# A change to a kernel

A Trainium2 kernel in Tile. Each change is traced through the code before it is run; then its result is given, and at the end why.

## The inputs

From the reference program:

~~~python
D_MODEL = 2048
BATCH = 1
SEQ = 512
DEPTH = 1
DEC_BATCH = 8
DEC_SEQ = 1
PAST_LEN = 2048
PAGE_SIZE = 128
HEAD_DIM = 128
N_MIX_HEADS = D_MODEL // HEAD_DIM
SB_HEADS = N_MIX_HEADS // 2
GDN_HEADS = N_MIX_HEADS - SB_HEADS
SB_WIDTH = SB_HEADS * HEAD_DIM
GDN_WIDTH = GDN_HEADS * HEAD_DIM
MIX_WIDTH = SB_WIDTH + GDN_WIDTH
SB_BLOCK = 128
SB_SCALE = HEAD_DIM ** -0.5
SB_LOGIT_BIAS_INIT = -8.0
GDN_CONV = 4
GDN_CONV_CH = 3 * GDN_WIDTH
GDN_CHUNK = 64
D_FF = ((8 * D_MODEL // 3 + 127) // 128) * 128
FFN_CONV = 3
PLE_DIM = 256
EPS = 1e-6
O_SB_Q = 0
O_SB_K = O_SB_Q + SB_WIDTH
O_SB_V = O_SB_K + SB_WIDTH
O_GDN_QKV = O_SB_V + SB_WIDTH
O_GDN_Z = O_GDN_QKV + GDN_CONV_CH
O_GDN_A = O_GDN_Z + GDN_WIDTH
O_GDN_B = O_GDN_A + GDN_HEADS
IN_COLS = O_GDN_B + GDN_HEADS
kernel_name = 'hymba_stickbreak_gdn_convffn_step'
_first_inputs = setup_inputs
_narrow_inputs = setup_inputs
~~~

The reference program's inputs, by name, type and shape:

~~~text
x_prompt: float32 [1, 512, 2048]
x_sample: float32 [8, 1, 2048]
cache_sb_k: float32 [1, 160, 128, 8, 128]
cache_sb_v: float32 [1, 160, 128, 8, 128]
page_table: int32 [8, 16]
state_gdn_conv: float32 [1, 8, 3, 3072]
state_gdn_rec: float32 [1, 8, 8, 128, 128]
state_ffn_conv: float32 [1, 8, 2, 5504]
p_prompt: float32 [1, 1, 512, 256]
p_sample: float32 [1, 8, 1, 256]
attn_norm: float32 [1, 2048]
w_in: float32 [1, 2048, 7184]
sb_logit_bias: float32 [1, 8]
sb_out_norm: float32 [1, 128]
gdn_conv_w: float32 [1, 4, 3072]
gdn_a_log: float32 [1, 8]
gdn_dt_bias: float32 [1, 8]
gdn_out_norm: float32 [1, 128]
w_out: float32 [1, 2048, 2048]
ffn_norm: float32 [1, 2048]
w_ffn_gate: float32 [1, 2048, 5504]
w_ffn_up: float32 [1, 2048, 5504]
ffn_conv_w: float32 [1, 3, 5504]
w_ffn_down: float32 [1, 5504, 2048]
ple_norm: float32 [1, 2048]
w_ple_gate: float32 [1, 2048, 2048]
w_ple_proj: float32 [1, 256, 2048]
final_norm: float32 [2048]
~~~

## The kernel

This version passes the check below. Parts that the changes do not touch are left out, as marked.

~~~python
import collections
import contextlib
import numpy as np
import concourse.bass as bass
import concourse.tile as tile
from concourse import mybir
F32 = mybir.dt.float32
F32R = mybir.dt.float32r
I32 = mybir.dt.int32
AF = mybir.ActivationFunctionType
ALU = mybir.AluOpType
AX = mybir.AxisListType
PSUM = bass.MemoryType.PSUM
DRAM = bass.MemoryType.DRAM
P = 128
D = 2048
T = 512
B = 8
TOK = T + B
HALF = TOK // 2
H = 8
HD = 128
KC = D // P
FF = 5504
FC = FF // P
FGROUPS = [9, 9, 9, 8, 8]
PAST = 2048
PAGE = 128
NPAGE = PAST // PAGE
DC = 4
NDC = HD // DC
SCALE = HD ** -0.5
EPS = 1e-6
NEG = -1e30
LATE = 30000
WB = (2, 2, 3)
VSPLIT = 4
AFTER = 2
MXB = 7
KK = 9.0
G_Q, G_KT, G_V, G_P, G_S, G_O = 9.0, 2.6, 19.5, 3.2, 3.2, 8.0
S_Z, S_Z2, S_L, S_PI, S_E, S_N = 1.9, 1.95, 11.0, 2.6, 4.5, 3.2
I_L = 3.2
SBC = 5
LSET = ()
IH = 1
EARLY = 3000
PPT = 12
SQ = [4]
PARTS = [[0, 1, 2, 3] + list(range(8, 16)), [4, 5, 6, 7]]
CST = ["ident", "upper", "tri", "carry", "mbias", "seld", "selg", "maskb", "ra", "rb"]
CSTW = [128, 128, 128, 128, 128, 32, 64, 8, 128, 128]
CSTO = {n: sum(CSTW[:i]) for i, n in enumerate(CST)}
VEC = ["attn", "ffn", "ple", "final", "sbn", "gdnn", "sbb", "sbbd", "alog", "dt", "alogp", "dtp", "gcw", "fcw"]
VECW = [16, 16, 16, 16, 1, 1, 8, 2, 8, 8, 1, 1, 96, 129]
VECO = {n: sum(VECW[:i]) for i, n in enumerate(VEC)}
def constants():
    i = np.arange(P)
    c = {}
    c["ident"] = np.eye(P)
    c["upper"] = i[:, None] <= i[None, :]
    c["slow"] = i[:, None] > i[None, :]
    c["tri"] = i[:, None] >= i[None, :]
    bh, r = i // 4, i % 4
    c["carry"] = (bh[:, None] == bh[None, :]) & (r[:, None] < r[None, :])
    c["mbias"] = np.where(i[:, None] < i[None, :], 0.0, NEG)
    s = np.zeros((P, 4, 8))
    s[i, (i // 4) % 4, i // 16] = 1
    c["seld"] = s.reshape(P, 32)
    c["selg"] = (i % 64)[:, None] == np.arange(64)[None, :]
    c["maskb"] = ((i % 64) // 8)[:, None] == np.arange(8)[None, :]
    ra = np.zeros((P, P))
    rb = np.zeros((P, P))
    for o in (0, 16):
        ra[o + i % 8, i] = 1
        rb[o + 8 + i % 8, i] = 1
    c["ra"], c["rb"] = ra, rb
    return np.ascontiguousarray(np.concatenate([np.asarray(c[n], np.float32) for n in CST + ["slow"]], axis=1))
def program(tc, i, o):
    nc = tc.nc
    V, S, G, PE = nc.vector, nc.scalar, nc.gpsimd, nc.tensor
    stack = {"left": [], "right": []}
    def pool(name, bufs, side="left", **kw):
        p = tc.tile_pool(name=name, bufs=bufs, side=side, reuse_waits="tile", **kw)
        e = p.__enter__()
        stack[side].append(p)
        return e
    def close(side="left", n=1):
        for _ in range(n):
            stack[side].pop().__exit__(None, None, None)
    dram = tc.tile_pool(name="scr", bufs=1, space=DRAM)
# ... lines 92 to 98 left out
    def mmt(name):
        return mp.tile([P, 2, 512], F32, name=name, tag="mm")
    def pst(name, tag="ps", bufs=1):
        return ps_pool.tile([P, 512], F32, name=name, tag=tag, bufs=bufs)
    flip = [0]
    def psr(name):
        flip[0] ^= 1
        return pst(name, f"rec{flip[0]}")
    cst = cp.tile([P, sum(CSTW)], F32, name="cst")
    vec = cp.tile([P, sum(VECW)], F32, name="vec")
    eps = cp.tile([P, 1], F32, name="eps")
    epsq = cp.tile([P, 1], F32, name="epsq")
    zero = cp.tile([P, 1], F32, name="zero")
    warm = cp.tile([P, 1], F32, name="warm")
    ones = cp.tile([P, P], F32, name="ones")
    slowr = cp.tile([P, P], F32R, name="slowr")
    def C(n):
        return ones if n == "ones" else cst[:, CSTO[n]:CSTO[n] + CSTW[CST.index(n)]]
    def VC(n, k=0, w=1):
        return vec[:, VECO[n] + k:VECO[n] + k + w]
    V.memset(eps, EPS)
    V.memset(epsq, 128.0 * EPS)
    V.memset(zero, 0.0)
    V.memset(ones, 1.0)
    def pv(t):
        return t[:, :, 0:256]
    def sv(t):
        return t[:, :, 256:260]
    def two(t):
        return t.rearrange("p (a c) -> p a c", a=2)
    def n4(t):
        return t.rearrange("p (n c) -> p n c", n=4)
    def q260(t):
        return t.rearrange("p (a c) -> p a c", a=2)
    class later:
        def __init__(self, by):
            self.by = by
        def __enter__(self):
            tc.cur_priority = tc.cur_priority + self.by
        def __exit__(self, *a):
            tc.cur_priority = tc.cur_priority - self.by
    def act_tiles(k):
        hi = ap_.tile([P, TOK], F32R, name=f"ah{k}")
        lo = ap_.tile([P, TOK], F32R, name=f"al{k}")
        return hi, lo
    def split_scaled(src, w, hi, lo):
        S.activation(hi, src, AF.Copy, scale=w)
        V.scalar_tensor_tensor(lo, src, w, hi.bitcast(F32), op0=ALU.mult, op1=ALU.subtract)
    def split(src, hi, lo):
        S.copy(hi, src)
        V.tensor_tensor(lo, src, hi.bitcast(F32), op=ALU.subtract)
    lanes = {}
    clock = [0.0]
    last_mm = [None]
    def spawn(lane, chain):
        lanes.setdefault(lane, [0.0, collections.deque()])[1].append(chain)
    def advance(lane):
        try:
            lane[0] = clock[0] + next(lane[1][0])
        except StopIteration:
            lane[1].popleft()
    def tick(us):
        clock[0] += us
        for lane in lanes.values():
            while lane[1] and lane[0] <= clock[0]:
                advance(lane)
    def drain(*names):
        for n in names:
            while n in lanes and lanes[n][1]:
                advance(lanes[n])
    def mmq(out, lhsT, rhs, start=True, stop=True):
        with tc.issue_after(last_mm[0]):
            return PE.matmul(out, lhsT=lhsT, rhs=rhs, start=start, stop=stop)
    def trq(out, x):
        with tc.issue_after(last_mm[0]):
            return PE.transpose(out, x, C("ident"))
    def load_logexp():
        return S.add_instruction(mybir.InstLoadActFuncSet(name=nc.get_next_instruction_name(), act_func_set_id=6,
                                                          engine=mybir.EngineType.Activation, ins=[], outs=[]))
    evacs = []
    last_wl = [None]
    def weights(src, n, cols=P, after=None, eng=None, pool=None):
        w = wp.tile([P, 8, P], F32, name="w", bufs=WB[0])[:, :n, :cols]
        wh = (pool or wp).tile([P, 8, P], F32R, name="wh", bufs=4 if pool else WB[1])[:, :n, :cols]
        wl = wp.tile([P, 8, P], F32R, name="wl", bufs=WB[2])[:, :n, :cols]
        nc.sync.dma_start(w, src)
        with contextlib.ExitStack() as st:
            if after is not None:
                st.enter_context(tc.issue_after(after))
            S.copy(wh, w)
        last_wl[0] = (eng or V).tensor_tensor(wl, w, wh.bitcast(F32), op=ALU.subtract).ins
        return wh, wl
    def products(srcs, units, acts, cols=P, eng=None, pool=None):
        pss = [mmt("mm") for _ in srcs]
        nk = len(acts)
        after = evacs[-2] if len(evacs) > 2 else None
        k = 0
        for u in units:
            ws = [weights(src[:, k:k + u], u, cols, after, eng, pool) for src in srcs]
            for kk in range(u):
                for ps, w in zip(pss, ws):
                    mm3(ps[:cols], w[0][:, kk, :], w[1][:, kk, :], acts[k], k == 0, k == nk - 1)
                k += 1
                tick(0.65 * len(pss))
        return pss
    def mm3(ps, wh, wl, act, first, last):
        hi, lo = act
        for n, (a, b) in enumerate(((wh, hi), (wh, lo), (wl, hi))):
            for hf in range(2):
                last_mm[0] = PE.matmul(ps[:, hf, 0:HALF], lhsT=a, rhs=b[:, hf * HALF:(hf + 1) * HALF],
                                       start=(first and n == 0), stop=(last and n == 2)).ins
    def product(src, units, acts, cols=P):
        return products([src], units, acts, cols)[0]
    def add_square(acc, src, first):
        if first:
            S.activation(acc, src, AF.Square)
        else:
            t = tp.tile([P, TOK], F32, name="sqt", bufs=SQ[0])
            S.activation(t, src, AF.Square)
            V.tensor_tensor(acc, acc, t, op=ALU.add)
    def rstd_of(parts, rp):
        v = tp.tile([P, TOK], F32, name="var", bufs=1)
        r = rp.tile([P, TOK], F32, name="rb", bufs=1)
        t = tp.tile([P, TOK], F32, name="sd", bufs=1)
# ... lines 223 to 234 left out
    acc = tp.tile([P, TOK], F32, name="acc", bufs=1)
    ppd = [dp.tile([P, TOK], F32, name=f"ppd{m}") for m in range(KC)]
    p_act = []
    def load_p(k):
        xr = tp.tile([P, TOK], F32, name="pr")
        nc.sync.dma_start(xr, i["p"][k])
        hi = tp.tile([P, TOK], F32R, name=f"ph{k}", bufs=1)
        lo = tp.tile([P, TOK], F32R, name=f"pl{k}", bufs=1)
        split(xr, hi, lo)
        p_act.append((hi, lo))
    xrs, sqs = [], [acc]
    def load_x(n):
        for k in range(len(xrs), len(xrs) + n):
            xr = tp.tile([P, TOK], F32, name=f"xr{k}", bufs=1)
# ... lines 249 to 253 left out
            else:
                t = tp.tile([P, TOK], F32, name=f"sq{k}", bufs=1)
# ... lines 256 to 258 left out
    def w_pp(j, lo=0, hi=8):
        return weights(i["w_pp"][j][:, lo:hi], hi - lo, eng=G if j else V)
    ppts = []
    def project(m, wh, wl, c):
# ... lines 263 to 265 left out
        t = tp.tile([P, TOK], F32, name="ppt", bufs=PPT)
        if m % 2 and m < 12:
            V.tensor_copy(q260(t), ps[:, :, 0:HALF])
        else:
# ... lines 270 to 291 left out
    slow = tp.tile([P, P], F32, name="slow", bufs=1)
# ... lines 293 to 310 left out
    def w_in(m):
        return product(i["w_in"][m], (8, 8), x_act)
# ... lines 313 to 315 left out
    dpool = pool("dec", 1, "right")
    gdnp = pool("gdn", 2, "right")
    tp = gdnp
    hpool = pool("query", 1)
    qs = [dpool.tile([P, 4, B], F32, name=f"qs{g}") for g in range(2)]
    ks = dpool.tile([P, H, B], F32, name="ks")
    vs = dpool.tile([P, H, B], F32, name="vs")
    mix_s = [cp.tile([P, w, B], F32, name=f"mix_s{w}_{j}") for j, w in enumerate((4, 4, 8))]
    mixd = [dp.tile([P, T], F32, name=f"mixd{k}") for k in range(2 * H)]
    pt = dpool.tile([P, 4], I32, name="pt")
    idx = dpool.tile([P, 2, NDC, 4], I32, name="idx")
# ... lines 327 to 331 left out
    def gather(src, g, dc):
        t = dpool.tile([P, 4, DC * PAGE], F32, name="kv", bufs=2)
        for pg in range(4):
            G.indirect_dma_start(out=t[:, pg], out_offset=None, in_=src,
                                 in_offset=bass.IndirectOffsetOnAxis(ap=idx[:, g, dc, pg:pg + 1], axis=0))
        return t.rearrange("p g (d t) -> p g d t", d=DC)
    def pstd(name):
        return pst(name, "dec")
    a2s = [None, None]
    def decode_k(g):
        if True:
            with later(-EARLY):
                qr = dpool.tile([P, P], F32, name="qr")
# ... lines 345 to 348 left out
                qd = dpool.tile([P, P], F32, name="qd")
                S.copy(qd, pq[:, :P])
            a2 = [dpool.tile([P, 4, PAGE], F32, name=f"dacc{j}") for j in range(2)]
# ... lines 352 to 368 left out
            inc = dpool.tile([P, 8 * PAGE], F32, name="inc", tag="junk")[:, :T]
# ... lines 370 to 372 left out
            nb = dpool.tile([P, 1], F32, name="nb")
# ... lines 374 to 378 left out
    def decode_v(g, lo=0, hi=NDC):
        if True:
            if lo == 0:
                ovs[g] = dpool.tile([P, P], F32, name="ov")
            A, ov = a2s[g], ovs[g]
            for dc in range(lo, hi):
                with later(LATE):
                    vt = gather(i["cv"], g, dc)
                    for d in range(DC):
                        junk = n4(dpool.tile([P, 8 * PAGE], F32, name="junk")[:, :4 * PAGE])
# ... lines 389 to 394 left out
            of = dpool.tile([P, 32], F32, name="os")
            S.copy(of, po[:, :32])
            sq = dpool.tile([P, 32], F32, name="sqs")
# ... lines 398 to 403 left out
    OFF = [0, 512, 896, 1152]
    def evac_nat(ps, nat, smp):
        e = S.copy(two(nat), pv(ps))
        evacs.append(e.ins)
        S.copy(smp.rearrange("p (a b) -> p a b", a=2), sv(ps))
        return e
    last_evac = [None]
    qd_ = [dp.tile([P, T], F32, name=f"qd{h}") for h in range(H)]
    def queries(h, ps, q):
        evac_nat(ps, q, qs[h // 4][:, h % 4])
        nc.sync.dma_start(qd_[h], q)
    for h in range(4):
        queries(h, first[h] if h < 2 else w_in(h), hpool.tile([P, T], F32, name="q", bufs=3))
    wab = hpool.tile([P, KC, 16], F32, name="wab")
    nc.sync.dma_start(wab, i["w_ab"])
    wabs = hpool.tile([P, KC, 32], F32R, name="wabs")
# ... lines 420 to 422 left out
    for k in range(KC):
        for j, w in ((0, 32), (1, 16)):
            for hf in range(2):
                PE.matmul(ps[:w, hf, 0:HALF], lhsT=wabs[:, k, 0:w], rhs=x_act[k][j][:, hf * HALF:(hf + 1) * HALF],
                          start=(k + j == 0), stop=(k == KC - 1 and j == 1))
    ab = hpool.tile([P, TOK], F32, name="ab")[:32]
    S.copy(q260(ab), ps[:32, :, 0:HALF])
    abs_ = dpool.tile([32, 8], F32, name="abs")
# ... lines 431 to 435 left out
    abt = dpool.tile([P, 4, 2, 16], F32, name="abt")
    S.copy(abt.rearrange("p n a h -> p (n a h)"), pab[:, :P])
    V.tensor_tensor(abt[:, :, 0], abt[:, :, 0], abt[:, :, 1], op=ALU.add)
    def gates(a_in, b_in, alog, dt, shape, nm):
        g = dpool.tile([P] + shape, F32, name=f"{nm}g")
        be = dpool.tile([P] + shape, F32, name=f"{nm}b")
        t = dpool.tile([P] + shape, F32, name=f"{nm}t")
        ea = dpool.tile([P] + shape, F32, name=f"{nm}e")
# ... lines 444 to 460 left out
    eg = dpool.tile([P, 3, 4, 8], F32, name="eg")
    S.activation(eg.rearrange("p a n h -> p (a n h)"), pg[:, :96], AF.Exp)
    neg = dpool.tile([P, 4, 8], F32, name="neg")
    V.tensor_scalar(neg, eg[:, 0], -1.0, None, op0=ALU.mult)
    decode_k(0)
    close()
    sbp = pool("sb", 1, "right")
    hpool = pool("gdnk", 1)
    ipool = pool("inv", 1)
    ed = [dp.tile([P, T], F32, name=f"ed{h}") for h in range(H)]
    Es = []
    gs = [hpool.tile([P, 4, H], F32R, name=f"gs{j}") for j in range(2)]
    split(gt, *gs)
    def decays(h):
        mgs = []
        for j in range(2):
            mg = hpool.tile([P, T], F32R, name=f"mg{j}")
            if j:
                for n in range(4):
                    S.activation(n4(mg)[:, n], C("upper"), AF.Copy, scale=gs[1].bitcast(F32)[:, n, h:h + 1])
            else:
                V.tensor_tensor(n4(mg), C("upper").unsqueeze(1).broadcast_to([P, 4, P]),
                                gs[0].bitcast(F32)[:, :, h].unsqueeze(2).broadcast_to([P, 4, P]), op=ALU.mult)
            mgs.append(mg)
        yield 3.0
        pd = psr("pd")
        for j in range(2):
            mmq(pd, slowr, mgs[j], j == 0, j == 1)
        E = hpool.tile([P, T], F32, name="E", bufs=3)
        S.activation(E, pd, AF.Exp)
        V.tensor_tensor(n4(E), n4(E), C("upper").unsqueeze(1).broadcast_to([P, 4, P]), op=ALU.mult)
        nc.sync.dma_start(ed[h], E)
        Es.append(E)
    for h in range(2):
        spawn("d", decays(h))
    drain("d")
    ghist = dpool.tile([P, 24, B, 3], F32, name="ghist")
    nc.sync.dma_start(ghist, i["gconv"])
    gcp = dpool.tile([P, 24, 3], F32, name="gcp")
    cs = dpool.tile([P, 3, B, H], F32, name="cs")
    def conv(ps, rs, cw, hist, width, nm):
        hw = width - 1
        cb = tp.tile([P, hw + T + B * width], F32, name=f"cb{nm}")
        samp = cb[:, hw + T:].rearrange("p (b f) -> p b f", f=width)
        G.memset(cb[:, 0:hw], 0.0)
        cur = samp[:, :, hw].rearrange("p (a b) -> p a b", a=2)
        if rs is None:
            evacs.append(S.copy(two(cb[:, hw:hw + T]), pv(ps)).ins)
            S.copy(cur, sv(ps))
        else:
            V.tensor_tensor(two(cb[:, hw:hw + T]), pv(ps), pv(q260(rs)), op=ALU.mult)
            V.tensor_tensor(cur, sv(ps), sv(q260(rs)), op=ALU.mult)
        S.copy(samp[:, :, 0:hw], hist)
        L = T + B * width
        y = tp.tile([P, L], F32, name=f"y{nm}")
        S.activation(y, cb[:, 0:L], AF.Copy, scale=cw[:, 0:1])
        for j in range(1, width):
            V.scalar_tensor_tensor(y, cb[:, j:j + L], cw[:, j:j + 1], y, op0=ALU.mult, op1=ALU.add)
        return cb, samp, y, y[:, T:].rearrange("p (b f) -> p b f", f=width)[:, :, width - 1]
    def gdn_conv(part, h, nm, cpool):
        m = part * H + h
        ps = w_in(24 + m)
        cb, samp, y, ys = conv(ps, None, VC("gcw", 4 * m, 4), ghist[:, m], 4, "g")
        S.copy(gcp[:, m], cb[:, T:T + 3])
        S.copy(ghist[:, m], samp[:, :, 1:4])
        c = cpool.tile([P, T], F32, name=nm, bufs=1 if nm == "gv" else 2)
        S.activation(c, y[:, 0:T], AF.Silu)
        S.activation(cs[:, part, :, h], ys, AF.Silu)
        return c
    def square_sums(c):
        sq = dpool.tile([P, T], F32, name="sqn", tag="sqh")
        S.activation(sq, c, AF.Square)
        pn = pst("pn")
        for n in range(4):
            mmq(pn[:, n:n + 1], sq[:, P * n:P * n + P], C("ones")[:, 0:1])
        return pn[:, 0:4]
    zs = dpool.tile([P, H, B], F32, name="zs")
    kd = [dp.tile([P, T], F32, name=f"kd{h}") for h in range(H)]
    ld = [dp.tile([P, 8, P], F32, name=f"ld{h}") for h in range(H // 2)]
    blk = ipool.tile([P, 32, 32], F32, name="blk", tag="i0")
    ssk = dpool.tile([P, 4, H], F32, name="ssk")
    bk = dpool.tile([P, 4, H], F32, name="bk")
    def k_chain(h, k, t0):
        nc.sync.dma_start(kd[h], k)
        yield max(0.0, t0 + KK - clock[0])
        pk = pst("pk")
        for n in range(4):
            kn = k[:, P * n:P * n + P]
            mmq(pk[:, P * n:P * n + P], kn, kn)
        jk = hpool.tile([P, 4, P], F32, name="jk")
        for n in range(4):
            V.scalar_tensor_tensor(jk[:, n], n4(pk)[:, n], 1.0, C("ident"), op0=ALU.mult, op1=ALU.mult, accum_out=ssk[:, n, h:h + 1])
        V.scalar_tensor_tensor(bk[:, :, h], ssk[:, :, h], EPS, bt[:, :, h], op0=ALU.add, op1=ALU.mult)
        V.reciprocal(bk[:, :, h], bk[:, :, h])
        L = hpool.tile([P, T], F32, name="L", bufs=2)
        for n in range(4):
            V.scalar_tensor_tensor(n4(L)[:, n], n4(pk)[:, n], bk[:, n, h:h + 1], n4(Es[h])[:, n], op0=ALU.mult, op1=ALU.mult)
        lh = ld[h // 2][:, 4 * (h % 2):4 * (h % 2) + 4]
        nc.sync.dma_start(lh, n4(L))
        for j in range(4):
            nc.sync.dma_start(blk[32 * j + 4 * h:32 * j + 4 * h + 4],
                              lh[32 * j:32 * j + 32, :, 32 * j:32 * j + 32].rearrange("s n c -> n s c"))
    for h in range(H):
        if h + 2 < H:
            spawn("d", decays(h + 2))
        spawn("k", k_chain(h, gdn_conv(1, h, "gk", hpool), clock[0]))
    drain("d", "k")
    X = ipool.tile([P, 32, 32], F32, name="X", tag="i1")
    XT = ipool.tile([P, 32, 32], F32, name="XT", tag="i2")
    tb = ipool.tile([P, 256], F32, name="tb", tag="i3")
    G.memset(X, 0.0)
    for r in range(32):
        G.memset(X[:, r, r:r + 1], 1.0)
    for j in range(31):
        nr, ncol = 31 - j, j + 1
# ... lines 576 to 583 left out
    xd = dp.tile([P, 32, 32], F32, name="xd")
    xtd = dp.tile([P, 32, 32], F32, name="xtd")
# ... lines 586 to 590 left out
    for n in range(2):
        M = ipool.tile([P, 2, 8, 64], F32, name=f"mlow{n}")
        zt1 = ipool.tile([P, 8, 128], F32, name=f"zt1{n}")
        TT = ipool.tile([P, 8, P], F32, name=f"TT{n}")
        for t in (M, zt1, TT):
            G.memset(t, 0.0)
        isets.append((M, zt1[:, :, 0:64], zt1[:, :, 64:128], TT))
    def four(nm, f, alloc=None):
        ps = (alloc or pst)(nm)
        for n in range(4):
            f(n4(ps)[:, n], n)
        return ps
    td = [dp.tile([P, 8, P], F32, name=f"td{h}") for h in range(H // 2)]
    def invert(hp):
        M, ZF, T1, TT = isets[hp % 2]
        M32, M64, Z2 = M[:, 0], M[0:64, 1], M[64:128, 1]
        for j in range(4):
            a, b = 32 * j, 32 * j + 32
            src = slice(32 * j + 8 * hp, 32 * j + 8 * hp + 8)
            c = a % 64
            nc.sync.dma_start(T1[a:b, :, c:c + 32], xd[src].rearrange("n r c -> r n c"))
            nc.sync.dma_start(TT[a:b, :, a:b], xtd[src].rearrange("n r c -> r n c"))
        lh = ld[hp]
        for a in (0, 64):
            nc.sync.dma_start(M32[a:a + 32, :, a // 2:a // 2 + 32], lh[a:a + 32, :, a + 32:a + 64])
        nc.sync.dma_start(M64, lh[0:64, :, 64:128])
        def level(nm, lhsT, rhs, w, rows=P):
            ps = pst(nm, "rec1")
            for n in range(8):
                mmq(ps[:rows, w * n:w * n + w], lhsT(n), rhs(n))
            return ps[:, :8 * w].rearrange("p (n c) -> p n c", n=8)
        yield I_L
        pz = level("pz1", lambda n: M32[:, n], lambda n: T1[:, n, 0:32], 32, 64)
        for a in (0, 32):
            V.tensor_copy(ZF[2 * a + 32:2 * a + 64, :, a:a + 32], pz[a:a + 32])
        yield I_L
        pp = level("pp", lambda n: TT[:, n, 0:64], lambda n: ZF[:, n, 0:32], 32, 64)
        V.tensor_scalar(T1[32:64, :, 0:32], pp[32:64], -1.0, None, op0=ALU.mult)
        yield I_L
        pt_ = level("ppt", lambda n: ZF[:, n], lambda n: TT[:, n].rearrange("p (a b c) -> p a b c", a=2, b=2)[:, :, 1], 64, 64)
        for a in (0, 32):
            V.tensor_scalar(TT[2 * a:2 * a + 32, :, 2 * a + 32:2 * a + 64], pt_[a:a + 32, :, a:a + 32], -1.0, None, op0=ALU.mult)
        yield I_L
        pz = level("pz2", lambda n: M64[:, n], lambda n: T1[0:64, n], 64, 64)
        S.copy(Z2, pz[0:64])
        yield I_L
        pq = level("pq2", lambda n: Z2[:, n], lambda n: TT[64:128, n, 64:128], 64, 64)
        V.tensor_scalar(TT[0:64, :, 64:128], pq[0:64], -1.0, None, op0=ALU.mult)
        nc.sync.dma_start(td[hp], TT)
    def gate_z(h):
        pz = w_in(48 + h)
        zt = qpool.tile([P, T], F32, name="zt", bufs=2)
        evacs.append(S.activation(two(zt), pv(pz), AF.Silu).ins)
        S.activation(zs[:, h].rearrange("p (a b) -> p a b", a=2), sv(pz), AF.Silu)
        return zt
    def psb(name):
        flip[0] ^= 1
        return pst(name, ("ps", "rec0")[flip[0]])
    def head_norm(po, w, dst):
        osb = sbp.tile([P, 640], F32, name="osb")[:, :T]
        S.copy(osb, po)
        sq = dpool.tile([P, T], F32, name="sqh")
        S.activation(sq, po, AF.Square)
        yield S_N
        pn = psb("pn")
        mmq(pn, C("ones"), sq)
        S.activation(sq, pn, AF.Ln, bias=eps, scale=1.0 / HD)
        S.activation(sq, sq, AF.Exp, scale=-0.5)
        V.scalar_tensor_tensor(osb, osb, w, sq, op0=ALU.mult, op1=ALU.mult)
        nc.sync.dma_start(dst, osb)
    def sb_head(h):
        qT = sbp.tile([P, T], F32, name="q", bufs=2)
        nc.sync.dma_start(qT, qd_[h])
        ps = w_in(H + h)
        kT = sbp.tile([P, T], F32, name="kT", bufs=2)
        evac_nat(ps, kT, ks[:, h])
        nc.sync.dma_start(o["kp"][h], kT)
        vT = sbp.tile([P, T], F32, name="vT")
        spawn("sb", sb_chain(h, qT, kT, vT, clock[0]))
        ps = w_in(2 * H + h)
        last_evac[0] = evac_nat(ps, vT, vs[:, h])
        nc.sync.dma_start(o["vp"][h], vT)
    def sb_chain(h, qT, kT, vT, t0):
        if h == 4:
            drain("gdn0")
        mb = sbp.tile([P, P], F32, name="mb")
        S.activation(mb, C("mbias"), AF.Identity, bias=VC("sbb", h))
        z = sbp.tile([P, 1280], F32, name="z")
        for j in range(4):
            w = T - P * j
            if j % 2 == 0:
                yield S_Z2 if j else max(0.0, t0 + S_Z - clock[0])
            pz = psb("pz")
            mmq(pz[:, :w], kT[:, P * j:P * j + P], qT[:, P * j:])
            V.scalar_tensor_tensor(z[:, OFF[j]:OFF[j] + P], pz[:, :P], SCALE, mb, op0=ALU.mult, op1=ALU.add)
            if j < 3:
                S.activation(z[:, OFF[j] + P:OFF[j] + w], pz[:, P:w], AF.Identity, bias=VC("sbb", h), scale=SCALE)
        l = sbp.tile([P, 1280], F32, name="l")
        ab = S.activation(l, z, AF.Abs)
        if h in LSET:
            with tc.issue_after(ab.ins):
                ab = load_logexp()
        with tc.issue_after(ab.ins):
            S.activation(l, l, AF.Exp, scale=-1.0)
        S.activation(l, l, AF.Ln, bias=1.0)
        V.scalar_tensor_tensor(l, z, 0.0, l, op0=ALU.max, op1=ALU.add)
        sm = sbp.tile([P, 640], F32, name="sm", tag="osb")
        s1, s0 = sm[:, 0:256], sm[:, 256:640]
        S.copy(s1[:, 0:P], l[:, OFF[2]:OFF[2] + P])
        S.copy(s0[:, 0:P], l[:, OFF[1]:OFF[1] + P])
        V.tensor_tensor(s1[:, P:], l[:, OFF[2] + P:OFF[2] + 256], l[:, OFF[3]:], op=ALU.add)
        V.tensor_tensor(s0[:, P:], l[:, OFF[1] + P:OFF[1] + 384], s1, op=ALU.add)
        rest = [s0, s1, l[:, OFF[3]:]]
        yield max(S_L, t0 + 10.4 + S_Z - clock[0])
        pvt = psb("pvt")
        for j in range(4):
            trq(pvt[:, P * j:P * j + P], vT[:, P * j:P * j + P])
        v = sbp.tile([P, T], F32, name="vtok")
        S.copy(v, pvt)
        for j in (3, 2, 1, 0):
            w = T - P * j
            lj = l[:, OFF[j]:OFF[j] + w]
            if j % 2:
                yield S_PI
            pi = psb("pi")
            mmq(pi[:, :w], C("tri"), lj, True, j == 3)
            if j < 3:
                mmq(pi[:, P:w], C("ones"), rest[j], False, True)
            zj = z[:, OFF[j]:OFF[j] + w]
            V.tensor_tensor(zj, zj, pi[:, :w], op=ALU.subtract)
        S.activation(z, z, AF.Exp)
        yield S_E
        po = psb("po")
        for j in range(4):
            w = T - P * j
            mmq(po[:, P * j:], v[:, P * j:P * j + P], z[:, OFF[j]:OFF[j] + w], j == 0, j == 3)
        yield from head_norm(po, VC("sbn"), mixd[h])
    for h in range(4):
        queries(4 + h, w_in(4 + h), sbp.tile([P, T], F32, name="q", bufs=2))
        sb_head(h)
        if h == 0:
            with tc.issue_after(last_evac[0].ins):
                S.activation(ssk, ssk, AF.Ln, bias=eps)
                S.activation(ssk, ssk, AF.Exp, scale=0.5)
        if h == IH:
            for hp in range(4):
                spawn(f"inv{hp % 2}", invert(hp))
    decode_k(1)
    decode_v(1, 0, VSPLIT)
    drain("inv0", "inv1")
    close()
    qpool = pool("gdnq", 1)
    hpool = pool("gdnh", 1)
    def rsqrt4(pl, x):
        seed = pl.tile([P, 4], I32, name="seed")
        y = pl.tile([P, 4], F32, name="rs")
        t = pl.tile([P, 4], F32, name="rt")
        V.tensor_scalar(seed, x.bitcast(I32), 1, None, op0=ALU.logical_shift_right)
        V.tensor_scalar(seed, seed, -1, 0x5F3759DF, op0=ALU.mult, op1=ALU.add)
        g = seed.bitcast(F32)
        for n in range(3):
            V.tensor_tensor(t, g, g, op=ALU.mult)
            V.scalar_tensor_tensor(t, t, -0.5, x, op0=ALU.mult, op1=ALU.mult)
            V.scalar_tensor_tensor(y, t, 1.5, g, op0=ALU.add, op1=ALU.mult)
            g = y
        return y
    def gdn_head(h):
        q = gdn_conv(0, h, "gq", qpool)
        t0 = clock[0]
        vz = []
        spawn(f"gdn{h % 2}", gdn_chain(h, q, vz, t0))
        vz.append(gdn_conv(2, h, "gv", qpool))
        vz.append(gate_z(h))
    def gdn_chain(h, q, vz, t0):
        k = qpool.tile([P, T], F32, name="krl", bufs=2)
        E = qpool.tile([P, T], F32, name="erl", bufs=2)
        nc.sync.dma_start(k, kd[h])
        nc.sync.dma_start(E, ed[h])
        TT = qpool.tile([P, 4, P], F32, name="trl", bufs=2)
        nc.sync.dma_start(TT, td[h // 2][:, 4 * (h % 2):4 * (h % 2) + 4])
        yield max(4.0, t0 + G_Q - clock[0])
        eq = hpool.tile([P, 4], F32, name="eq", bufs=2)
        V.tensor_scalar(eq, square_sums(q), HD * EPS, HD * EPS * EPS, op0=ALU.mult, op1=ALU.add)
        def sl(t, n):
            return t[:, P * n:P * n + P]
        yield G_KT
        pqk = four("pqk", lambda d, n: mmq(d, sl(k, n), sl(q, n)))
        AT = E
        V.tensor_tensor(AT, pqk, E, op=ALU.mult)
        yield G_KT
        pkt = four("pkt", lambda d, n: trq(d, sl(k, n)))
        kt = hpool.tile([P, 4, P], F32, name="kt", bufs=2)
        V.tensor_tensor(kt, n4(pkt), eg[:, 1, :, h].unsqueeze(2).broadcast_to([P, 4, P]), op=ALU.mult)
        yield max(G_KT, t0 + G_V - clock[0])
        v = vz[0]
        pvt = four("pvt", lambda d, n: trq(d, sl(v, n)))
        vt = hpool.tile([P, 4, P], F32, name="vt", bufs=2)
        V.tensor_tensor(vt, n4(pvt), ssk[:, :, h].unsqueeze(2).broadcast_to([P, 4, P]), op=ALU.mult)
        O = vt
        par = h % 2
        if par == 0:
            drain("sb")
        St = None
        for n in range(4):
            pr = pst("pr", f"rec{par}")
            if n:
                yield G_S
                mmq(pr[:, 0:P], sl(k, n), St)
                mmq(pr[:, P:2 * P], sl(q, n), St)
                R = hpool.tile([P, P], F32, name=f"R{par}")
                V.scalar_tensor_tensor(R, pr[:, 0:P], neg[:, n, h:h + 1], vt[:, n], op0=ALU.mult, op1=ALU.add)
                qS = hpool.tile([P, P], F32, name=f"qS{par}")
                S.activation(qS, pr[:, P:2 * P], AF.Copy, scale=eg[:, 0, n, h:h + 1])
            else:
                R = vt[:, 0]
            yield G_P
            mmq(pr[:, 0:P], TT[:, n], R)
            vn = hpool.tile([P, P], F32, name=f"vn{par}")
            S.activation(vn, pr[:, 0:P], AF.Copy, scale=bk[:, n, h:h + 1])
            yield G_P
            mmq(pr[:, 2 * P:3 * P], kt[:, n], vn)
            mmq(pr[:, 3 * P:4 * P], sl(AT, n), vn)
            S2 = hpool.tile([P, P], F32, name=f"St{par}", bufs=2)
            if n:
                V.scalar_tensor_tensor(S2, St, eg[:, 2, n, h:h + 1], pr[:, 2 * P:3 * P], op0=ALU.mult, op1=ALU.add)
                V.tensor_tensor(O[:, n], pr[:, 3 * P:4 * P], qS, op=ALU.add)
            else:
                V.tensor_copy(S2, pr[:, 2 * P:3 * P])
                V.tensor_copy(O[:, n], pr[:, 3 * P:4 * P])
            St = S2
        nc.sync.dma_start(o["recp"][h], St)
        ss = hpool.tile([P, 4], F32, name="ss")
        jk = hpool.tile([P, P], F32, name=f"R{par}")
        for n in range(4):
            S.activation(jk, O[:, n], AF.Square, accum_out=ss[:, n:n + 1])
        V.scalar_tensor_tensor(ss, ss, 1.0 / HD, eq, op0=ALU.mult, op1=ALU.add)
        rs = rsqrt4(hpool, ss)
        V.tensor_tensor(O, O, rs.unsqueeze(2).broadcast_to([P, 4, P]), op=ALU.mult)
        yield G_O
        zt = vz[1]
        pot = four("pot", lambda d, n: trq(d, O[:, n]), lambda nm: pst(nm, f"rec{par}"))
        mo = zt
        V.scalar_tensor_tensor(mo, pot, VC("gdnn"), zt, op0=ALU.mult, op1=ALU.mult)
        nc.sync.dma_start(mixd[H + h], mo)
    for h in range(H):
        gdn_head(h)
    nc.sync.dma_start(o["gcp"], gcp)
    nc.sync.dma_start(o["gcs"], ghist)
    def delta_decode():
        cf = cs.rearrange("p a b h -> p a (b h)")
        sq = dpool.tile([P, 2, 64], F32, name="sqd")
        S.activation(sq, cf[:, 0:2], AF.Square)
        pn = pstd("pn")
        PE.matmul(pn[:, :128], lhsT=C("ones"), rhs=sq.rearrange("p a c -> p (a c)"), start=True, stop=True)
        S.activation(sq[:, 0], pn[:, 0:64], AF.Ln, bias=epsq, scale=128.0)
        S.activation(sq[:, 1], pn[:, 64:128], AF.Ln, bias=eps, scale=1.0)
        S.activation(sq, sq, AF.Exp, scale=-0.5)
        V.tensor_tensor(cf[:, 0:2], cf[:, 0:2], sq, op=ALU.mult)
        rep = dpool.tile([P, 8 * PAGE], F32, name="rep", tag="junk")[:, :3 * P].rearrange("p (a r c) -> p a r c", a=3, r=2)
        V.tensor_copy(rep, cf.unsqueeze(2).broadcast_to([P, 3, 2, 64]))
        pr = pstd("pr")
        for a in range(3):
            PE.transpose(pr[:, P * a:P * a + P], rep[:, a].rearrange("p r c -> p (r c)"), C("ident"))
        qkv = dpool.tile([P, 3, P], F32, name="qkv")
        S.copy(qkv.rearrange("p a d -> p (a d)"), pr[:, :3 * P])
        qp, kp, vpf = qkv[:, 0], qkv[:, 1], qkv[:, 2]
        vp = dpool.tile([P, 64], F32, name="vp")
        for hf in range(2):
            V.tensor_copy(vp[64 * hf:64 * hf + 64], vpf[64 * hf:64 * hf + 64, 64 * hf:64 * hf + 64])
        pab2 = pstd("pab2")
        abp = dpool.tile([P, 2], F32, name="abp")
        j8 = dpool.tile([P, 8], F32, name="j8")
        for a, nm in enumerate(("ra", "rb")):
            PE.matmul(pab2[:, 8 * a:8 * a + 8], lhsT=C(nm)[:32], rhs=abs_, start=True, stop=True)
        for a in range(2):
            V.scalar_tensor_tensor(j8, pab2[:, 8 * a:8 * a + 8], 1.0, C("maskb"), op0=ALU.mult, op1=ALU.mult,
                                   accum_out=abp[:, a:a + 1])
        gd, bd = gates(abp[:, 0:1], abp[:, 1:2], VC("alogp"), VC("dtp"), [1], "d")
        V.reciprocal(bd, bd)
        egd = dpool.tile([P, 1], F32, name="egd")
        S.activation(egd, gd, AF.Exp)
        def state(c):
            t = dpool.tile([P, 2, 1024], F32, name="st", tag="kv", bufs=2)
            nc.sync.dma_start(t.rearrange("p a c -> p (a c)"), i["rec"][:, c * 2048:c * 2048 + 2048])
            return t
        sqk = dpool.tile([P, 2, 64], F32, name="sqk")
        with later(LATE):
            for c in range(4):
                t = state(c)
                for a in range(2):
                    ch = c * 2 + a
                    s3 = t[:, a].rearrange("p (k v) -> p k v", v=64)
                    for w, vecp in enumerate((qp, kp)):
                        tmp = dpool.tile([P, 8 * PAGE], F32, name="gtmp", tag="junk").rearrange("p (k v) -> p k v", k=16)
                        V.tensor_tensor(tmp, s3, vecp[:, 16 * ch:16 * ch + 16].unsqueeze(2).broadcast_to([P, 16, 64]), op=ALU.mult)
                        part = sqk[:, w] if ch == 0 else dpool.tile([P, 64], F32, name="dpart")
# ... lines 887 to 890 left out
        vnw = dpool.tile([P, 64], F32, name="vnw")
        V.tensor_tensor(vnw, vp, sqk[:, 1], op=ALU.subtract)
        V.tensor_scalar(vnw, vnw, bd, None, op0=ALU.mult)
        qk = dpool.tile([P, 1], F32, name="qk")
        jq = dpool.tile([P, P], F32, name="jq", tag="qr")
        V.scalar_tensor_tensor(jq, qp, 1.0, kp, op0=ALU.mult, op1=ALU.mult, accum_out=qk)
        of = dpool.tile([P, P], F32, name="of", tag="qd")
# ... lines 898 to 903 left out
        og = dpool.tile([P, 64], F32, name="og")
        S.copy(og, po[:, :64])
        sq2 = dpool.tile([P, 64], F32, name="sq2")
# ... lines 907 to 914 left out
    def delta_update(kp, vnw, egd, state):
        for c in range(4):
            t = state(c)
            for a in range(2):
                ch = c * 2 + a
                s3 = t[:, a].rearrange("p (k v) -> p k v", v=64)
                tmp = dpool.tile([P, 8 * PAGE], F32, name="gtmp", tag="junk").rearrange("p (k v) -> p k v", k=16)
                V.tensor_tensor(tmp, kp[:, 16 * ch:16 * ch + 16].unsqueeze(2).broadcast_to([P, 16, 64]),
                                vnw.unsqueeze(1).broadcast_to([P, 16, 64]), op=ALU.mult)
                V.scalar_tensor_tensor(s3, s3, egd, tmp, op0=ALU.mult, op1=ALU.add)
            nc.sync.dma_start(o["recs"][:, c * 2048:c * 2048 + 2048], t.rearrange("p a c -> p (a c)"))
    dd = delta_decode()
    decode_v(1, VSPLIT)
    for h in range(4, H):
        sb_head(h)
        if h == SBC:
            drain("gdn0", "gdn1")
            close(n=2)
            fpool = pool("res", 1)
            mpool = pool("mix", 1)
            NRES = 9
            hres = [fpool.tile([P, TOK], F32, name=f"h{m}") for m in range(NRES)]
    nc.sync.dma_start(o["ks"], ks)
    nc.sync.dma_start(o["vs"], vs)
    for part in range(2):
        mix_act = []
        if part:
            drain("sb")
        for k in PARTS[part]:
            if part:
                xr = tp.tile([P, 547], F32, name="mx", tag="cbg")[:, :TOK]
            else:
                xr = mpool.tile([P, TOK], F32, name="mx", bufs=MXB)
# ... lines 948 to 952 left out
        if part == 0:
            close()
            fpool2 = pool("res2", 1)
            hres += [fpool2.tile([P, TOK], F32, name=f"h{m}") for m in range(NRES, KC)]
        for m in range(KC):
# ... lines 958 to 960 left out
            else:
                xr = tp.tile([P, 544], F32, name="xr", tag="yg")[:, :TOK]
# ... lines 963 to 965 left out
    def norm_act(wname):
        acts = []
        acc = npool.tile([P, TOK], F32, name="acc")
        for k in range(KC):
            hi, lo = act_tiles(k)
            split_scaled(hres[k], VC(wname, k), hi, lo)
            acts.append((hi, lo))
        for k in range(KC):
            add_square(acc, hres[k], k == 0)
        return acts, acc
# ... lines 976 to 981 left out
    fhist = gpool.tile([P, FC, B, 2], F32, name="fhist")
    nc.sync.dma_start(fhist, i["fconv"])
    fcp = gpool.tile([P, FC, 2], F32, name="fcp")
    fcs = gpool.tile([P, FC, B, 2], F32, name="fcs")
    f0 = 0
    for gsz in FGROUPS:
        g_act = []
        for c in range(gsz):
# ... lines 990 to 996 left out
            sl_ = tp.tile([P, TOK], F32, name="sl")
# ... lines 998 to 1002 left out
            hi = gpool.tile([P, TOK], F32R, name=f"gh{c}")
            lo = gpool.tile([P, TOK], F32R, name=f"gl{c}")
# ... lines 1005 to 1018 left out
    accf = gpool.tile([P, TOK], F32, name="accf")
    def ple_gate(m, ps, c, t, pp):
        h = hres[m][:, c]
        wide = len(ps.shape) > 2
        V.tensor_tensor(q260(t) if wide else t, ps, q260(rstd[0]) if wide else rstd[0][:, c], op=ALU.mult)
        sg = S.activation(t, t, AF.Sigmoid)
        V.tensor_tensor(t, t, pp[:, c], op=ALU.mult)
        V.tensor_tensor(h, h, t, op=ALU.add)
        return sg
    def ple_in(m):
        pp = tp.tile([P, TOK], F32, name="pp", bufs=3)
        nc.sync.dma_start(pp, ppd[m])
        return pp
    full = slice(0, TOK)
    for m in range(KC - 2):
# ... lines 1034 to 1036 left out
        ple_gate(m, ps[:, :, 0:HALF], full, tp.tile([P, TOK], F32, name="pg"), ple_in(m))
# ... lines 1038 to 1041 left out
    for m in tail:
        for u in range(2):
            w = wp.tile([P, 8, P], F32, name="w", bufs=WB[0])
            wh = gpool.tile([P, 8, P], F32R, name=f"th{m}_{u}")
            wl = gpool.tile([P, 8, P], F32R, name=f"tl{m}_{u}")
# ... lines 1047 to 1051 left out
    def final_norm(hf, sqs):
# ... lines 1053 to 1057 left out
        v = gpool.tile([P, HALF], F32, name="fv")
        r = gpool.tile([P, HALF], F32, name=f"fr{hf}")
        t = gpool.tile([P, HALF], F32, name="ft")
# ... lines 1061 to 1065 left out
        for m in range(0, KC, 2):
            y = gpool.tile([P, 2, HALF], F32, name="y", bufs=7)
# ... lines 1068 to 1072 left out
    for hf in range(2):
        c = slice(hf * HALF, (hf + 1) * HALF)
        for j, m in enumerate(tail):
            ps = mmt("mm")[:, 0, 0:HALF]
            for k in range(KC):
                if hf and j == 0 and k == 8:
                    final_norm(0, sqs[0])
                wh, wl = wt[m, k // 8]
                hi, lo = g_act[k]
                for n, (a, b) in enumerate(((wh, hi), (wh, lo), (wl, hi))):
                    with tc.issue_after(last_mm[0]):
                        last_mm[0] = PE.matmul(ps, lhsT=a[:, k % 8], rhs=b[:, c], start=(k == 0 and n == 0),
                                               stop=(k == KC - 1 and n == 2)).ins
            sg = ple_gate(m, ps, c, tp.tile([P, TOK], F32, name="pg")[:, 0:HALF], pps[j])
            sq = tp.tile([P, TOK], F32, name="sqt")[:, 0:HALF]
# ... lines 1088 to 1097 left out
def layout(a):
    f = np.ascontiguousarray
    d = {}
    def halves(p, s):
        return f(np.concatenate([p[0][:256], s[:4, 0], p[0][256:], s[4:, 0]], axis=0).T.reshape(-1, P, TOK))
    def wl(w):
        k, m = w.shape
        return f(w.reshape(k // P, P, m // P, P).transpose(2, 1, 0, 3))
# ... lines 1106 to 1135 left out
    v["gdnn"] = a["gdn_out_norm"][0][:, None]
    sb, al, dt = a["sb_logit_bias"][0], a["gdn_a_log"][0], a["gdn_dt_bias"][0]
    v["sbb"] = np.broadcast_to(sb, (P, 8))
    h4 = (i // 4) % 4
    v["sbbd"] = np.stack([sb[h4], sb[4 + h4]], axis=1)
    v["alog"] = np.broadcast_to(al, (P, 8))
    v["dt"] = np.broadcast_to(dt, (P, 8))
# ... lines 1143 to 1148 left out
OUTS = {"y": [KC, P, TOK], "kp": [H, P, T], "vp": [H, P, T], "ks": [P, H, B], "vs": [P, H, B], "gcp": [P, 24, 3],
# ... lines 1150 to 1164 left out
def kernel(**inputs):
# ... lines 1166 to 1170 left out
    for n, a in lay.items():
        arrays[f"in_{n}"] = a
        ins[n] = nc.dram_tensor(f"in_{n}", a.shape, mybir.dt.from_np(a.dtype), kind="ExternalInput").ap()
    for n, s in OUTS.items():
        outs[n] = nc.dram_tensor(f"out_{n}", s, F32, kind="ExternalOutput").ap()
# ... lines 1176 to 1180 left out
~~~

## The check

Each version is built for the chip and then run in the instruction-level simulator with its race detector on. The run must end, and the outputs must be finite and agree with the reference within bounds. A version can fail by a data race, a semaphore race, a deadlock, NaN or inf, wrong values, a read of memory that it has not written, or a refusal by the build. The simulator fills memory that was never written with NaN and refuses most reads of bytes that still belong to an earlier tile. Tile gives a tile its slot at its first write; tiles of one tag take their slots in the order in which the code first writes them, while other ready work may be reordered; a deadlock over slots is found when the kernel is built.

## Change 1, to the kernel above

~~~diff
--- before.py
+++ after.py
@@ -39,7 +39,7 @@
 MXB = 7
 KK = 9.0
 G_Q, G_KT, G_V, G_P, G_S, G_O = 9.0, 2.6, 19.5, 3.2, 3.2, 8.0
-S_Z, S_Z2, S_L, S_PI, S_E, S_N = 1.9, 1.95, 11.0, 2.6, 4.5, 3.2
+S_Z, S_Z2, S_L, S_PI, S_E, S_N = 2.6, 2.6, 11.0, 2.6, 4.5, 3.2
 I_L = 3.2
 SBC = 5
 LSET = ()
@@ -166,6 +166,10 @@
         for n in names:
             while n in lanes and lanes[n][1]:
                 advance(lanes[n])
+    done = set()
+    def until(lane, mark):
+        while mark[1] >= 0 and mark not in done and lane in lanes and lanes[lane][1]:
+            advance(lanes[lane])
     def mmq(out, lhsT, rhs, start=True, stop=True):
         with tc.issue_after(last_mm[0]):
             return PE.matmul(out, lhsT=lhsT, rhs=rhs, start=start, stop=stop)
@@ -523,6 +527,10 @@
         cb, samp, y, ys = conv(ps, None, VC("gcw", 4 * m, 4), ghist[:, m], 4, "g")
         S.copy(gcp[:, m], cb[:, T:T + 3])
         S.copy(ghist[:, m], samp[:, :, 1:4])
+        if nm == "gv":
+            until(f"gdn{(h - 1) % 2}", ("gv", h - 1))
+        if nm == "gq":
+            until(f"gdn{h % 2}", ("end", h - 2))
         c = cpool.tile([P, T], F32, name=nm, bufs=1 if nm == "gv" else 2)
         S.activation(c, y[:, 0:T], AF.Silu)
         S.activation(cs[:, part, :, h], ys, AF.Silu)
@@ -639,6 +647,7 @@
         nc.sync.dma_start(td[hp], TT)
     def gate_z(h):
         pz = w_in(48 + h)
+        until(f"gdn{h % 2}", ("end", h - 2))
         zt = qpool.tile([P, T], F32, name="zt", bufs=2)
         evacs.append(S.activation(two(zt), pv(pz), AF.Silu).ins)
         S.activation(zs[:, h].rearrange("p (a b) -> p a b", a=2), sv(pz), AF.Silu)
@@ -659,12 +668,14 @@
         V.scalar_tensor_tensor(osb, osb, w, sq, op0=ALU.mult, op1=ALU.mult)
         nc.sync.dma_start(dst, osb)
     def sb_head(h):
+        until("sb", ("v", h - 2))
         qT = sbp.tile([P, T], F32, name="q", bufs=2)
         nc.sync.dma_start(qT, qd_[h])
         ps = w_in(H + h)
         kT = sbp.tile([P, T], F32, name="kT", bufs=2)
         evac_nat(ps, kT, ks[:, h])
         nc.sync.dma_start(o["kp"][h], kT)
+        until("sb", ("v", h - 1))
         vT = sbp.tile([P, T], F32, name="vT")
         spawn("sb", sb_chain(h, qT, kT, vT, clock[0]))
         ps = w_in(2 * H + h)
@@ -707,6 +718,7 @@
             trq(pvt[:, P * j:P * j + P], vT[:, P * j:P * j + P])
         v = sbp.tile([P, T], F32, name="vtok")
         S.copy(v, pvt)
+        done.add(("v", h))
         for j in (3, 2, 1, 0):
             w = T - P * j
             lj = l[:, OFF[j]:OFF[j] + w]
@@ -784,6 +796,7 @@
         yield max(G_KT, t0 + G_V - clock[0])
         v = vz[0]
         pvt = four("pvt", lambda d, n: trq(d, sl(v, n)))
+        done.add(("gv", h))
         vt = hpool.tile([P, 4, P], F32, name="vt", bufs=2)
         V.tensor_tensor(vt, n4(pvt), ssk[:, :, h].unsqueeze(2).broadcast_to([P, 4, P]), op=ALU.mult)
         O = vt
@@ -832,6 +845,7 @@
         mo = zt
         V.scalar_tensor_tensor(mo, pot, VC("gdnn"), zt, op0=ALU.mult, op1=ALU.mult)
         nc.sync.dma_start(mixd[H + h], mo)
+        done.add(("end", h))
     for h in range(H):
         gdn_head(h)
     nc.sync.dma_start(o["gcp"], gcp)
~~~

### Trace

1. Hunks, in the diff's order.
 - `S_Z, S_Z2` go from 1.9, 1.95 to 2.6, 2.6. This delays the emission of the `pz` steps and everything after them in `sb_chain`.
 - `done`, `until`: host-side helpers that advance one lane until a mark is set.
 - `gdn_conv`: `until` before the first write of `gv` (1 buffer) and `gq` (2).
 - `gate_z`: `until` before `zt` (2 buffers).
 - `sb_head`: `until` before `q`, `kT` (2 buffers each) and `vT` (1).
 - Marks `("v", h)`, `("gv", h)` and `("end", h)` are added. No shape, engine or operand changes.

2. Does `until` end, and can it re-enter a generator? Its callers are main-line functions, not chains. `("end", h)` is added in the same `next` that raises StopIteration, so the loop stops there. Negative marks skip through `mark[1] >= 0`. A re-entry needs `gdn_chain` at `drain("sb")` while `sb_chain(4)` sits in its `drain("gdn0")`. `gdn_head(7)` and the K product of `sb_head(4)` run before chain 4 is spawned, so chain 6 is about 62 us past its `t0`; its drain point is near 20 us. Closed.

3. Can `until` reach `vz[0]` or `vz[1]` too early? The `gv` call advances the other parity's lane, whose chain h-1 already has both entries. The `gate_z` mark was already met by the `gq` call in the same head, so chain h is not touched. Closed by `until(f"gdn{h % 2}", ("end", h - 2))` in `gdn_conv`.

4. Are the guarded tiles ordered? For `vT`, `until("sb", ("v", h - 1))` emits the four `trq` reads of the old `vT` first. At h = 6, chain 5 is still behind, and the call pushes it past `pvt`. `qT` and `kT` of h-2 are read by the `pz` matmuls, which precede the `v` mark. Closed.

5. What does the delay do to tags that no mark guards? `dpool` has one buffer. `head_norm` writes `sq` (tag `sqh`), then `yield S_N`, then `mmq(pn, C("ones"), sq)`. `square_sums` writes `name="sqn", tag="sqh"`. If `square_sums` of `gdn_chain(0)` is emitted between those halves for `sb_chain(3)`, two live tiles compete for one slot. `drain("sb")` comes later in `gdn_chain`, after `pvt`, so it does not prevent this.

6. Count in ticks of 0.65 from `t0` of `sb_chain(3)`. Each product is 16 ticks. The V product ends at tick 16, and `gdn_conv(0, 0, ...)` ends its product at tick 32, where `gdn_chain(0)` gets its `t0`. Its first step, at tick 33, yields until `t0 + 9.0`; 9.0 / 0.65 = 13.85, so `square_sums` is emitted at tick 46. `until` does nothing here, since h = 0 gives negative marks.

7. New `sb_chain(3)`, without rounding slips: `pz` at ticks 4 and 8. `S_L` 11.0 is 16.92 ticks, so `pvt` falls at 25. The `S_PI` steps fall at 29 and 33, `S_E` (6.92) at 40, `S_N` (4.92) at 45. That is one tick before 46. The old constants give 3, 6, 23, 27, 31, 38, 43. The margin falls from three ticks to one, and 2.6 is exactly four ticks, so rounding matters.

8. Clock value. Visible products before `t0` of chain 3: queries 2 and 3, eight K-part convolutions, three sb heads of three products, and two products of head 3: 21 × 10.4 = 218.4. `first[0]` and `first[1]` are produced in left-out lines. If they go through `products` with two sources, which its signature takes and the printed `product` never uses, they add 16 × 1.3 = 20.8, making 239.2. That addition is an inference.

9. Rounding at 239.2. Below 256 the grid is 2^-45; 0.65 rounds up by 0.2 of a unit and 2.6 rounds down by 0.2, so four ticks reach the target: `pz` at 4 and 8, `pvt` at 25 (clock 255.45). Beyond 256 the grid is 2^-44; 0.65 rounds down by 0.4 unit and 2.6 rounds up by 0.4, so four ticks fall short and the step slips to a fifth. For the wait that crosses 256, both parities of the starting value were tried: the target is n+4a+2, and the clock after four ticks is n+4a or n+4a+1. It slips as well. The `S_PI` steps land at 30 and 35, `S_E` at 42, `S_N` at 47.

10. Emission is therefore: tick 42 writes the old `sqh`; tick 46 emits `square_sums`; tick 47 emits the matmul reading the old `sqh`. With the old constants the last step falls at 44 or 45 even with slips, ahead of 46, consistent with the passing version.

11. Is this order fatal, or can scheduling reorder it? `square_sums` takes `pst("pn")`, tag `ps`, one buffer. `head_norm` takes `psb("pn")`. Eight `psr` calls in `decays` leave `flip` at 0. Each sb chain makes 11 `psb` calls (four `pz`, `pvt`, four `pi`, `po`, `pn`), so chain 3's `pn` is call 44, `flip` is 0, and the tag is `ps`. Tiles of tag `ps` are first written in code order, so chain 3's `pn` comes after that of `square_sums`.

12. The cycle: the new `sqh` write waits for release of the old `sqh`; that release needs `mmq(pn, C("ones"), sq)`; that write of `ps` waits for the `square_sums` tile of `ps`; that tile's matmuls read the new `sqh`. Nothing breaks the ring, and `issue_after(last_mm[0])` adds no way round it. With clock 218.4 instead, no slip occurs and the order would be safe at 45 against 46.

13. Other places. Chains 0 to 2 finish within the 48-tick head period, with no `square_sums` running. In heads 4 to 7 the lag grows, but `q`, `kT` and `vT` are now guarded, and `drain("gdn0")` keeps `rec0` exclusive. No new unwritten read appears; the marks only pull steps of earlier chains forward, and the main line has already written what those chains read.

14. Forecast: the added marks are sound for the tiles they name, but the longer `S_Z` and `S_Z2` push `head_norm` of head 3 past `square_sums` of head 0, and `sqh` with `ps` forms a slot cycle, found at build. The remaining doubt is the clock contribution of the left-out lines that make `first`.

Verdict before the run: it deadlocks (chance of passing: 24 in 100).

### Result

The version deadlocked.

~~~text
DeadlockException: Deadlock detected!
Tile krl_7480 (needed by I-7482, InstDMACopy from kernel.py::779) is waiting for a slot of tag 'krl' (without tag= or offset=, a tile's tag is its name) of pool 'gdnq' (bufs=2); all of that tag's slots are held by krl_6554, krl_6989.
Tile erl_7481 (needed by I-7483, InstDMACopy from kernel.py::780) is waiting for a slot of tag 'erl' (without tag= or offset=, a tile's tag is its name) of pool 'gdnq' (bufs=2); all of that tag's slots are held by erl_6555, erl_6990.
Tile trl_7484 (needed by I-7485, InstDMACopy from kernel.py::782) is waiting for a slot of tag 'trl' (without tag= or offset=, a tile's tag is its name) of pool 'gdnq' (bufs=2); all of that tag's slots are held by trl_6558, trl_6993.
Tile q_11574 (needed by I-11575, InstDMACopy from kernel.py::673) is waiting for a slot of tag 'q' (without tag= or offset=, a tile's tag is its name) of pool 'sb' (bufs=2); all of that tag's slots are held by q_10903, q_11227.
Tile mb_11536 (needed by I-11537, InstActivation from kernel.py::688) is waiting for a slot of tag 'mb' (without tag= or offset=, a tile's tag is its name) of pool 'sb' (bufs=1); all of that tag's slots are held by mb_11085.
Tile sqn_6663 (needed by I-6664, InstActivation from kernel.py::540) is waiting for a slot of tag 'sqh' of pool 'dec' (bufs=1); all of that tag's slots are held by sqh_6636.
Tile gv_7127 (needed by I-7128, InstActivation from kernel.py::535) is waiting for a slot of tag 'gv' (without tag= or offset=, a tile's tag is its name) of pool 'gdnq' (bufs=1); all of that tag's slots are held by gv_6701.
Tile cbg_8073 (needed by I-8074, InstMemset from kernel.py::509) is waiting for a slot of tag 'cbg' (without tag= or offset=, a tile's tag is its name) of pool 'gdn' (bufs=2); all of that tag's slots are held by cbg_7594, cbg_7912.
[cut]
~~~

## Trying a fix

Steps 10 and 12 found it: `sqn_6663` (I-6664, line 540) waits for `sqh`, held by `sqh_6636`; the list is cut. The new `S_Z, S_Z2` set it off. Repair: empty lane `sb` before `square_sums`; moving the existing `drain("sb")` up needs no extra memory.

~~~diff
--- before.py
+++ after.py
@@ -782,4 +782,7 @@
         nc.sync.dma_start(TT, td[h // 2][:, 4 * (h % 2):4 * (h % 2) + 4])
         yield max(4.0, t0 + G_Q - clock[0])
+        par = h % 2
+        if par == 0:
+            drain("sb")
         eq = hpool.tile([P, 4], F32, name="eq", bufs=2)
         V.tensor_scalar(eq, square_sums(q), HD * EPS, HD * EPS * EPS, op0=ALU.mult, op1=ALU.add)
@@ -801,7 +804,4 @@
         V.tensor_tensor(vt, n4(pvt), ssk[:, :, h].unsqueeze(2).broadcast_to([P, 4, P]), op=ALU.mult)
         O = vt
-        par = h % 2
-        if par == 0:
-            drain("sb")
         St = None
         for n in range(4):
~~~

Chain 3's `head_norm` is emitted whole before `square_sums(q)`, so both `sqh` and `ps` follow one order. Later even chains find lane `sb` empty, so no generator is re-entered; chain 7's `square_sums` precedes the spawn of `sb_chain(4)`. No tile grows and `rec0` stays exclusive. The other printed waits look downstream; the remaining risk is a second cycle in heads 4 to 7, hidden by the cut list. Chance of passing: 85 in 100.

The patched version passed the check.

The run confirms that the version builds and passes the check; it was not run on a chip. The patch cures the fault: lane `sb` is empty before `square_sums(q)` of each even chain, whatever the delays, with 2.6 kept. Chain 3 gives up what is left of its last `S_N` wait. `sb_chain(4)` drains only `gdn0`, so `gdn_chain(7)` still relies on `G_Q` to emit its `square_sums` before that chain is spawned.

## Why change 1 failed

The rule: a tile waits, when all of its tag's slots are held, until a holder is released, and first writes of one tag keep code order. Two chains that share the one-buffer tags `sqh` and `ps` must therefore not have one chain's writes fall between the other's write of `sqh` and its last read where that read waits, as here through `ps`, on those writes. Before the change, 1.9 and 1.95 let chain 3 finish first; the `drain("sb")` after `pvt` came too late to ensure it.

On a chip. The build stops while the instructions are being ordered, so no program exists and nothing reaches a chip.

The trace in hindsight. The verdict was right. Steps 5 to 12 decided it, and the cause is the real one.

Step 9 needed a start clock of 239.2, whose 20.8 for `first` was inferred from left-out lines; 218.4 gives no slip. The ids settle the slip. From `sqh_6636`: one activation, four ticks of six matmuls (24), the `eq` tile, then `sqn_6663`; 1 + 24 + 1 + 1 = 27. So the old `sqh` was written four ticks before `square_sums`, at 42 against 46, with no `pn` matmul of chain 3 between, as step 10 says.

Step 11's `ps` parity assumes no unseen `psr` or `psb` call; the printed part of the message, which is cut, does not name `ps`. The trace named no second fault, and the run of the patched version showed none.

To carry over. When a change retunes emission delays between interleaved chains, list each tag that two chains share. Where one chain's first write can fall while the other chain still holds the slot it needs, check whether a use that the holder has yet to make waits, as here through a second shared tag, on that first write; only such a ring deadlocks. A margin of a tick or two also needs the clock's floating-point rounding checked.
